# A change to a kernel

A Trainium2 kernel in raw Bass. Each change is traced through the code before it is run; then its result is given, and at the end why.

## The inputs

From the reference program:

~~~python
D_MODEL = 1024
BATCH = 1
SEQ = 512
DEPTH = 2
CHUNK = 64
N_MIXERS = 2
POOL_WINDOWS = (2, 4, 8, 16)
N_POOL_GROUPS = len(POOL_WINDOWS)
POOL_GROUP_DIM = D_MODEL // N_POOL_GROUPS
CONV_WIDTH = 3
D_FF = ((8 * D_MODEL // 3 + 255) // 256) * 256
N_SUB = 3
N_MOD = 3
RMS_EPS = 1e-6
N_POOL_LAYERS = (DEPTH + 1) // 2
N_CONV_LAYERS = DEPTH // 2
DEPTH_2 = 1
D_MIX = D_MODEL
SB_HEADS = 8
SB_HEAD_DIM = 64
D_SB = SB_HEADS * SB_HEAD_DIM
D_RG = D_MIX - D_SB
RG_BLOCKS = 8
RG_BLOCK_DIM = D_RG // RG_BLOCKS
CONV_WIDTH_2 = 4
RG_C = 8.0
D_IN_PROJ = 3 * D_SB + 2 * D_RG
Q_BLOCK = 128
PEER_HEADS = 8
PEER_N_KEYS = 128
PEER_N_EXPERTS = PEER_N_KEYS * PEER_N_KEYS
PEER_D_KEY = 256
PEER_HALF = PEER_D_KEY // 2
PEER_TOPK = 16
TOKEN_CHUNK = 128
EPS = 1e-6
_drawn_inputs = setup_inputs
def setup_inputs(seed=0):
    out = dict(first_inputs(seed))
    for name, value in second_inputs(seed + 1).items():
        if name != "x":
            out[name + "_2"] = value
    return out
def setup_inputs(seed=0):
    import zlib
    import numpy as np
    out = dict(_drawn_inputs(seed))
    spreads = {}
    factors = {'q_norm_2': 5.19,
     'k_norm_2': 5.398,
     'rg_b_a_2': 32.041,
     'rg_b_x_2': 8.0,
     'out_norm_sb_2': 9.241,
     'out_norm_rg_2': 9.088,
     'norm_ffn_2': 9.897}
    for name, (base, spread) in spreads.items():
        noise = np.random.default_rng([zlib.crc32(name.encode()), seed]).standard_normal(out[name].shape)
        drawn = base * np.exp(spread * noise) if base else spread * noise
        out[name] = __import__('jax').numpy.asarray(drawn.astype(out[name].dtype))
    for name, factor in factors.items():
        out[name] = (out[name] * factor).astype(out[name].dtype)
    return out
~~~

## The kernel

This version passes the check below. Parts that the changes do not touch are left out, as marked.

~~~python
import concourse.bass as bass
from concourse import mybir
import numpy as np
F32 = mybir.dt.float32
F32R = mybir.dt.float32r
BF16 = mybir.dt.bfloat16
U32 = mybir.dt.uint32
ALU = mybir.AluOpType
ACT = mybir.ActivationFunctionType
AXX = mybir.AxisListType.X
P = 128
T = 512
D = 1024
KT = D // P
# ... lines 15 to 43 left out
N_SMALL = _at
# ... lines 45 to 87 left out
def build(nc, stream, ada, c_rows, smalls, consts, smalls2, consts2, keys, u_rows, xin, out):
# ... lines 89 to 98 left out
    small = place("small", 96, [P, N_SMALL], F32)
# ... lines 100 to 104 left out
    mean_d = place("mean_d", 99, [P, P], F32)
# ... lines 106 to 209 left out
    psum = [nc.alloc_psum_tensor(f"bank{b}", [P, T], F32) for b in range(8)]
# ... lines 211 to 220 left out
    x_ready = sem("x_ready")
# ... lines 222 to 242 left out
    bank_done = sem("bank_done")
# ... lines 244 to 336 left out
    def S(name, k=0, n=1):
        return small[:, SMALL[name] + k:SMALL[name] + k + n]
# ... lines 339 to 353 left out
    SUB_NORM = {0: 0, 1: 2, 2: 3, 3: 5}
    n_groups = N_GROUPS
    with nc.Block() as block:
        @block.sync
        def _(sp):
            sp.dma_start(small[:, :], smalls).then_inc(const_landed, 16)
            sp.dma_start(mean_d[:, :], consts[:, 0:P]).then_inc(const_landed, 16)
# ... lines 361 to 383 left out
        def _(pool):
# ... lines 385 to 396 left out
            lo_range(0, SEG["up"][0] + LOOK + LEAD_AT[TT])
            def gather(q):
                rows, cell = (u_rows, cell_u) if q < PICKS else (v_rows, cell_v)
                if q >= RING:
                    pool.wait_ge(ring_used, q - RING + 1)
                c = q % PICKS
                pool.indirect_dma_start(ring[:, q % RING, :], None, rows,
                                        bass.IndirectOffsetOnAxis(ap=cell[:, c:c + 1], axis=0)).then_inc(ring_landed[q % RING], 16)
            pool.wait_ge(cells_ready, 1)
            pool.wait_ge(x_stored, 16)
            for q in range(2 * PICKS):
                gather(q)
        @block.scalar
        def _(act):
            def hi(c, i=None, m=0):
                if c >= n_groups:
                    return
                s = c % R
                act.wait_ge(raw_landed[s], at(16 * (c // R + 1), i, 16 * m // R))
                if c >= R:
                    act.wait_ge(pe_groups, at(c - R + 1, i, m))
                act.activation(whi[:, s, :, :], raw[:, s, :, :], ACT.Copy).then_inc(hi_ready, 1)
            def ada_load(c, i=None, m=0):
                s = c % 2
                if c >= 2 * KT + 2:
                    act.wait_ge(ada_used, at(c - 1, i, m))
                src = ada[c] if i is None else ada[bass.ds(i * m + c, 1)].rearrange("a p d -> (a p) d")
                act.dma_start(ada_raw[:, s, :], src).then_inc(ada_landed[s], 16)
            def square(n, k, src=x, t0=0):
                s0 = tiles_before(ALL_NORMS, n)
                if n == 0 and k == 0:
                    act.wait_ge(const_landed, 64)
                elif 0 < n < 8 or n == 10:
                    act.wait_ge(x_ready, KT * (min(n, 8) - 1) + k + 1)
                if s0 + k >= 2:
                    act.wait_ge(sq_used, s0 + k - 1)
                act.activation(sq[:, k % 2, :], src[:, t0 + k, :], ACT.Square).then_inc(sq_ready, 1)
            def norm(n, h_out, src=x, t0=0, squared=0):
                for k in range(squared, NORM_TILES[n]):
                    square(n, k, src, t0)
                act.wait_ge(ms_ready, n + 1)
                act.activation(std[:, :], psum[7][:, :], ACT.Sqrt, bias=S("eps") if n < 7 else S2("eps2")).then_inc(std_ready, 1)
                if h_out is not None:
                    for k in range(NORM_TILES[n]):
                        act.wait_ge(xn_ready, tiles_before(SCALED_NORMS, n) + k + 1)
                        h_out(n, k)
            def h_high(n, k):
                o_k = k + (4 if n == 9 else 0)
                act.activation(hhi[:, o_k, :], h32[:, o_k, :], ACT.Identity, bias=shift_of(n, k)).then_inc(hhi_ready, 1)
            def ffn(q):
                g0 = SEG[f"ffn{q}_in"][0]
                it0 = ADA_AT.get(q)
                def tile(j, i, units=False):
                    g = g0 + 2 * j
                    t = FT * q + j
                    hi(g + LOOK, i, 2 * BODY)
                    hi(g + LOOK + 1, i, 2 * BODY)
                    act.wait_ge(pe_groups, at(g + 1, i, 2 * BODY))
                    if t >= 2:
                        act.wait_ge(u_mul, at(t - 1, i, BODY))
                    act.activation(silu[:, j % 2, :], psum[2 * (j % 2)][:, :], ACT.Silu).then_inc(silu_ready, 1)
                    act.wait_ge(u_mul, at(t + 1, i, BODY))
                    act.activation(uhi[:, j, :] if i is None else uhi[:, bass.ds(i * BODY + j, 1), :].rearrange("p a t -> p (a t)"), u32[:, j % 2, :], ACT.Copy).then_inc(uhi_ready, 1)
                    if units:
                        for k in range(2):
                            ada_load(KT * it0 + 2 * j + k, i, KT)
                for j in range(BODY):
                    tile(j, None, it0 is not None)
                with act.Fori(0, BODIES - 1) as i:
                    for j in range(BODY, 2 * BODY):
                        tile(j, i, it0 is not None)
                for j in range(BODY * BODIES, FT):
                    tile(j, None)
                g1 = SEG[f"ffn{q}_out"][0]
                for half in range(2):
                    c = g1 + half * (FT // 2) + LOOK
                    hi(c)
                    if q == 0:
                        for k in range(4):
                            ada_load(KT * LATE + 4 * half + k)
# ... lines 477 to 482 stand in the diff
            for k in range(KT):
                act.dma_start(first_raw[:, k, :, :], ada[2 * k:2 * k + 2].rearrange("a p d -> p a d")).then_inc(first_landed[k], 16)
            act.wait_ge(cond_landed, 16)
            act.activation(cond_row[:, :], cond_raw[:, :], ACT.Silu).then_inc(cond_ready, 1)
            for k in range(KT):
                square(0, k)
            for c in range(LOOK):
                hi(c)
            norm(0, h_high, squared=KT)
            ffn(0)
            def pool_out(n, k):
                if k == 0:
                    act.wait_ge(coef_ready, 2)
                if k >= 2:
                    act.wait_ge(pool_mixed, k - 1)
                act.activation(pad0[:, k % 2, 16:16 + T], xn[:, k % 2, :], ACT.Identity, bias=shift_of(n, k), scale=scale_of(n, k)).then_inc(pool_h, 1)
                if k >= 1:
                    pool_round(k - 1)
# ... lines 501 to 515 stand in the diff
                hi(g + LOOK, i, 12)
                act.wait_ge(pe_groups, at(g + 1, i, 12))
                if j >= 2:
                    act.wait_ge(cu_ready, at(j - 1, i, 4))
                act.activation(cgate[:, j % 2, :], psum[3 * (j % 2)][:, :], ACT.Copy).then_inc(cgate_ready, 1)
                hi(g + LOOK + 1, i, 12)
                hi(g + LOOK + 2, i, 12)
                act.wait_ge(y32_ready, at(j + 1, i, 4))
                act.activation(yhi[:, j, :], y32[:, j % 2, :], ACT.Copy).then_inc(yhi_ready, 1)
            for j in range(KT):
                conv_tile(j, None)
            g0 = SEG["conv_out"][0]
            for c in range(KT):
                hi(g0 + c + LOOK)
                if c >= 2:
                    square(5, c - 2)
            norm(5, h_high, squared=KT - 2)
            act.wait_ge(mod_ready, 18)
            act.dma_start(small2[:, :], smalls2).then_inc(const2_landed, 16)
            act.dma_start(sq_plain[:, :, :], consts2[:, 0:N_PLAIN, :]).then_inc(const2_landed, 16)
            act.dma_start(round_raw[:, :], consts2[:, N_PLAIN:, :].rearrange("p a n -> p (a n)")).then_inc(const2_landed, 16)
            act.wait_ge(const2_landed, 48)
            act.activation(sq_round[:, :, :].rearrange("p a n -> p (a n)"), round_raw[:, :], ACT.Copy).then_inc(const2_ready, 1)
# ... lines 539 to 545 stand in the diff
                act.wait_ge(xc_ready, c + 1)
                act.activation(xc_hi[:, c, :], xc[:, c, :], ACT.Copy).then_inc(xc_hi_ready, 1)
            act.wait_ge(setup_done, 3)
            for c in range(CT):
                hi(g0 + c + LOOK)
                act.wait_ge(pe_groups, g0 + c + 1)
                if c >= 2:
                    act.wait_ge(xc_ready, c - 1)
                act.activation(xpad[:, c % 2, 8:8 + T], psum[c][:, :], ACT.Copy).then_inc(xpad_ready, 1)
                if c:
                    round_xc(c - 1)
            g0 = SEG["qk"][0]
            def q_std(t):
                act.wait_ge(qms_ready, t + 1)
                if t:
                    act.wait_ge(qrstd_ready, t)
                act.activation(qstd[:, :], psum[6 + t % 2][:, :], ACT.Sqrt, bias=S2("eps2")).then_inc(qstd_ready, 1)
            def q_round(t):
                act.wait_ge(qn_ready, t + 1)
                dst = q_hi if t < CT else k_hi
                act.activation(dst[:, t % CT, :], qn[:, t % 2, :], ACT.Copy).then_inc(qhi_ready, 1)
            for t in range(2 * CT):
                hi(g0 + t + LOOK)
                act.wait_ge(pe_groups, g0 + t + 1)
                if t >= 2:
                    act.wait_ge(qms_ready, t - 1)
                act.activation(qsq[:, t % 2, :], psum[QK_BANK[t % 4]][:, :], ACT.Square).then_inc(qsq_ready, 1)
                if t == 0:
                    round_xc(CT - 1)
                if t:
                    q_std(t - 1)
                if t >= 2:
                    q_round(t - 2)
            q_std(2 * CT - 1)
            q_round(2 * CT - 2)
            q_round(2 * CT - 1)
            hi(SEG["gates"][0] + LOOK)
            act.wait_ge(decay_step, DECAY_STEPS)
            for c in range(CT):
                if c < CT - 1:
                    act.wait_ge(gate_products, c + 1)
                else:
                    act.wait_ge(pe_groups, SEG["gates"][0] + 1)
                b = 2 * (c % 2)
                act.activation(r_gate[:, c, :], psum[b][:, :], ACT.Sigmoid, bias=S2("b_a", c)).then_inc(gates_ready, 1)
                act.activation(i_gate[:, c, :], psum[b + 1][:, :], ACT.Sigmoid, bias=S2("b_x", c)).then_inc(gates_ready, 1)
                act.wait_ge(gates_ready, 2 * c + 2)
                act.activation(tanh_a[:, c, :], r_gate[:, c, :], ACT.Tanh, scale=decay[:, 7, c:c + 1]).then_inc(tanh_ready, 1)
            for c in range(CT):
                act.activation(a_dec[:, c, :], r_gate[:, c, :], ACT.Exp, scale=decay[:, 7, c:c + 1]).then_inc(a_ready, 1)
            for c in range(CT):
                act.wait_ge(rg_neg, c + 1)
                act.activation(r_gate[:, c, :], tanh_a[:, c, :], ACT.Sqrt, scale=-1.0).then_inc(rg_root, 1)
            g0 = SEG["gr"][0]
            for c in range(CT):
                hi(g0 + c + LOOK)
                act.wait_ge(pe_groups, g0 + c + 1)
                act.wait_ge(rg_step, 3 * (c + 1))
                act.activation(xc[:, c, :], psum[4 + c][:, :], ACT.Gelu_apprx_tanh).then_inc(gelu_ready, 1)
            g0 = SEG["v"][0]
            for c in range(CT):
                hi(g0 + c + LOOK)
            act.wait_ge(pe_groups, g0 + CT)
            act.wait_ge(q_ready, 2 * CT)
            act.wait_ge(rg_done, CT)
            for c in range(CT):
                act.activation(v_hi[:, c, :], psum[c][:, :], ACT.Copy).then_inc(vhi_ready, 1)
            act.preload_act_table_set("natural_log_exp_and_others")
            steps = [0]
            def weights(u):
                h, i = UNITS[u]
                n = T - P * i
                act.wait_ge(expo_ready, u + 1)
                if u >= 2:
                    act.wait_ge(w_ready, u - 1)
                act.activation(w32[:, u % 2, 0:n], psum[u % 4][:, 0:n], ACT.Exp).then_inc(w32_ready, 1)
            for u, (h, i) in enumerate(UNITS):
                n = T - P * i
                act.wait_ge(z_ready, u + 1)
                if u >= 2:
# ... lines 626 to 638 left out
            for n, t0 in ((8, 0), (9, CT)):
                norm(n, h_high, o, t0)
# ... lines 641 to 643 left out
            for c in range(KT):
                hi(g0 + c + LOOK)
                if c >= 2:
                    square(10, c - 2)
            norm(10, h_high, squared=KT - 2)
            act.dma_start(x_kept, x[:, :, :]).then_inc(x_stored, 16)
            g0 = SEG["query"][0]
            for t in range(HP):
# ... lines 652 to 656 left out
                if t == 2:
                    act.wait_ge(h_turned, 1)
                    for half in range(2):
                        act.activation(h_row[:, half * T:(half + 1) * T], psum[6 + half][:, :], ACT.Copy).then_inc(h_row_ready, 1)
# ... lines 661 to 690 left out
            def take_rows(c):
                act.wait_ge(hot_used, c + 1)
                for half in range(2):
                    k = TC * (c % CHUNKS) + 4 * half
                    act.activation(spread[:, :, k:k + 4].rearrange("p m t -> p t m"),
                                   psum[2 * (c % 2) + half][:, :].rearrange("p (t m) -> p t m", t=4), ACT.Copy).then_inc(spread_ready, 1)
# ... lines 697 to 762 left out
            for half in range(2):
                act.activation(y[:, 0, half * T:(half + 1) * T], psum[half][:, :], ACT.Copy).then_inc(y0_ready, 1)
# ... lines 765 to 773 left out
        def _(dve):
# ... lines 775 to 781 left out
            def ada_finish(it, i=None, m=0):
                dve.wait_ge(ada_used, at(KT * (it + 1), i, KT * m))
                cols = mod[:, it * KT:(it + 1) * KT] if i is None else mod[:, bass.ds(i * KT + it * KT, KT)]
                bias = S("ada_b", it * KT, KT) if i is None else small[:, bass.ds(i * KT + (SMALL["ada_b"] + it * KT), KT)]
# ... lines 786 to 820 left out
            def ffn(q):
                g0 = SEG[f"ffn{q}_in"][0]
                it0 = ADA_AT.get(q)
                n = SUB_NORM[q]
# ... lines 825 to 855 left out
                for half in range(2):
                    if q == 0:
                        ada_units(KT * LATE + 4 * half, 4)
                    if half:
                        for k in range(4):
                            add_square(n + 1, k)
                    for d in range(4):
                        k = half * 4 + d
                        if d < 3:
                            dve.wait_ge(bank_done, 3 * (2 * q + half) + d + 1)
                        else:
                            dve.wait_ge(pe_groups, g1 + (half + 1) * (FT // 2))
                        dve.scalar_tensor_tensor(x[:, k, :], psum[4 - 4 * half + d][:, :],
                                                 coef[:, 1, n * KT + k:n * KT + k + 1], x[:, k, :],
                                                 ALU.mult, ALU.add).then_inc(x_ready, 1)
# ... lines 871 to 931 left out
            for k in range(KT):
                if k in (0, 4):
                    dve.wait_ge(pe_groups, SEG["pool"][0] + k // 4 + 1)
                dve.scalar_tensor_tensor(x[:, k, :], psum[k][:, :], coef[:, 1, KT + k:KT + k + 1], x[:, k, :],
                                         ALU.mult, ALU.add).then_inc(x_ready, 1)
# ... lines 937 to 972 left out
            for k in range(KT):
                dve.wait_ge(pe_groups, g0 + k + 1)
                dve.scalar_tensor_tensor(x[:, k, :], psum[k][:, :], coef[:, 1, 4 * KT + k:4 * KT + k + 1], x[:, k, :],
                                         ALU.mult, ALU.add).then_inc(x_ready, 1)
# ... lines 977 to 1006 left out
            for k in range(KT):
                dve.scalar_tensor_tensor(x[:, k, :], x[:, k, :], S("final_g", k), rstd[:, :],
                                         ALU.mult, ALU.mult).then_inc(x_ready, 1)
# ... lines 1010 to 1106 left out
            for k in range(KT):
                dve.wait_ge(pe_groups, g0 + k + 1)
                dve.tensor_tensor(x[:, k, :], psum[k][:, :], x[:, k, :], ALU.add).then_inc(x_ready, 1)
# ... lines 1110 to 1120 left out
            def best_keys(t):
                h, half = t // 2, t % 2
                dve.wait_ge(scores_done, t + 1)
                s = [psum[2 + t % 2][:, tt * P:(tt + 1) * P] for tt in range(TT)]
                v, ix = top_v[:, h, half, :, :], top_i[:, h, half, :, :]
# ... lines 1126 to 1170 left out
            def best_pairs(tt):
# ... lines 1172 to 1196 left out
                for half in range(2):
                    sel(dve.tensor_tensor(is_pos[:, :, :, :], iota_b[:, 0:TOP].unsqueeze(1).unsqueeze(1).to_broadcast(grid),
                                          pos_b[:, half, :, :].unsqueeze(3).to_broadcast(grid), ALU.is_equal))
                    seld()
                    sel(dve.tensor_tensor(prod[:, :, :, :], is_pos[:, :, :, :],
                                          top_b[:, :, half, tt, :].unsqueeze(2).to_broadcast(grid), ALU.mult))
                    seld()
                    if half == 0 and tt >= 2:
                        dve.wait_ge(turned, tt - 1)
                    sel(dve.tensor_reduce(chosen[:, half, :].rearrange("p (h r) -> p h r", h=PH), prod[:, :, :, :], AXX, ALU.add))
# ... lines 1207 to 1248 left out
                for k in range(ON_ACT, TC):
                    t = TC * c + k
                    ins = dve.tensor_scalar(hot_w[:, s, k, :], iota_b[:, :], pick_m[:, t:t + 1], pick_w[:, t:t + 1], ALU.is_equal, ALU.mult)
                ins.then_inc(hot_ready, 1)
            for j in range(DT):
                rows(CHUNKS * j)
                for k in range(CHUNKS):
                    if k + 1 < CHUNKS:
                        rows(CHUNKS * j + k + 1)
                    low()
                    dot(1 + k % 2)
                for k in range(GAPS[j] - 4 * (j == DT - 1)):
                    low()
                    dot(2 - (k % 4 == 3))
            down = SEG["down"][0]
            def out_step(m):
                dve.wait_ge(g_landed[m % 4], 16 * (m // 4 + 1))
                dve.wait_ge(a_landed[m % 4], 16 * (m // 4 + 1))
                if m >= 2:
                    dve.wait_ge(we_ready, m - 1)
                dve.tensor_tensor(we32[:, m % 2, :], act_in[:, m % 4, :], g_ring[:, m % 4, :], ALU.mult).then_inc(we_mul, 1)
                if m >= AHEAD:
                    low()
                dve.wait_ge(we_hi_ready, m + 1)
                dve.tensor_tensor(we[:, m % WSLOTS, 1, :], we32[:, m % 2, :], we[:, m % WSLOTS, 0, :].bitcast(F32),
                                  ALU.subtract).then_inc(we_ready, 1)
            def add_row(n=1):
                for q in range(cursor[1], cursor[1] + n):
                    c = q - PICKS
                    dve.wait_ge(ring_landed[q % RING], 16 * (q // RING + 1))
                    dve.wait_ge(ring_used, q)
                    dve.scalar_tensor_tensor(y[:, 0, :], ring[:, q % RING, :], act_w[:, c:c + 1], y[:, 0, :],
                                             ALU.mult, ALU.add).then_inc(ring_used, 1)
                cursor[1] += n
            for k in range(4):
                low()
                dot(2 - (k == 3))
                if k:
                    out_step(k - 1)
            assert cursor == [down + AHEAD, PICKS]
            out_step(3)
            dve.wait_ge(gel_ready, 1)
            dve.tensor_tensor(act_w[:, :], gel[:, :], gain0[:, :], ALU.mult).then_inc(act_w_ready, 1)
            for m in range(4, 8):
                out_step(m)
            dve.wait_ge(y0_ready, 2)
            dve.wait_ge(act_w_ready, 1)
            for m in range(8, NK):
                out_step(m)
                add_row(1 + (m % 15 == 8))
            assert cursor == [n_groups, 2 * PICKS]
            for tt in range(1, TT):
                dve.wait_ge(y_sums, tt)
                dve.tensor_copy(y[:, tt, 0:T], psum[2 * tt][:, :]).then_inc(y_left, 1)
        @block.tensor
        def _(pe):
            def three(bank, s, b, rhi, rlo, start, stop, last=None):
                pe.matmul(bank, whi[:, s, b, :], rhi, start=start, stop=False)
                pe.matmul(bank, whi[:, s, b, :], rlo, start=False, stop=False)
                return pe.matmul(bank, wlo[:, s, b, :], rhi, start=False, stop=stop)
            def row_group(bank, c, i=None, m=0, hi=None, lo=None, first=None, ready=h_ready):
                hi = hhi if hi is None else hi
                lo = hlo if lo is None else lo
                pe.wait_ge(lo_ready, at(c + 1, i, m))
                for k in range(GB):
                    if first is not None:
                        pe.wait_ge(ready, first + k + 1)
                    mm = three(bank, c % R, k, hi[:, k, :], lo[:, k, :], k == 0, k == GB - 1)
                mm.then_inc(pe_groups, 1)
            def first_pair(banks, c, first):
                pe.wait_ge(lo_ready, c + 2)
                for k in range(GB):
                    pe.wait_ge(hhi_ready, first + k + 1)
                    for g in range(2):
                        s = (c + g) % R
                        pe.matmul(banks[g][:, :], whi[:, s, k, :], hhi[:, k, :], start=k == 0, stop=False)
                        pe.matmul(banks[g][:, :], wlo[:, s, k, :], hhi[:, k, :], start=False, stop=False)
                for k in range(GB):
                    pe.wait_ge(h_ready, first + k + 1)
                    for g in range(2):
# ... lines 1329 to 1334 stand in the diff
                pe.matmul(psum[7][:, :], weights, sqsum[:, :], start=True, stop=True).then_inc(ms_ready, 1)
            def ffn(q, h_first):
                g0 = SEG[f"ffn{q}_in"][0]
                def tile(j, i):
                    t = FT * q + j
                    if j >= 2:
                        pe.wait_ge(u_mul, at(t - 1, i, BODY))
                    row_group(psum[2 * (j % 2)][:, :], g0 + 2 * j, i, 2 * BODY)
                    row_group(psum[2 * (j % 2) + 1][:, :], g0 + 2 * j + 1, i, 2 * BODY)
                first_pair(psum[0:2], g0, h_first)
                for j in range(1, BODY):
                    tile(j, None)
                with pe.Fori(0, BODIES - 1) as i:
                    for j in range(BODY, 2 * BODY):
                        tile(j, i)
                for j in range(BODY * BODIES, FT):
                    tile(j, None)
                g1 = SEG[f"ffn{q}_out"][0]
                def out_group(half, f, i):
                    c = g1 + half * (FT // 2) + f
                    pe.wait_ge(lo_ready, at(c + 1, i, 4))
                    pe.wait_ge(u_ready, at(FT * q + 2 * f + 2, i, 8))
                    last = i is None and f == FT // 2 - 1
                    if i is None:
                        tiles = [(uhi[:, 2 * f + a, :], ulo[:, 2 * f + a, :]) for a in range(2)]
                    else:
                        tiles = [[z[:, bass.ds(i * 8 + 2 * f + a, 1), :].rearrange("p a t -> p (a t)") for z in (uhi, ulo)] for a in range(2)]
                    for d in range(4):
                        for a in range(2):
                            mm = three(psum[4 - 4 * half + d][:, :], c % R, a * 4 + d, *tiles[a],
                                       f == 0 and a == 0, last and a == 1)
                        if last and d < 3:
                            mm.then_inc(bank_done, 1)
                    mm.then_inc(pe_groups, 1)
                for half in range(2):
                    if half:
                        pe.wait_ge(u_mul, FT * (q + 1))
                    out_group(half, 0, None)
                    with pe.Fori(0, 2) as i:
                        for f in range(1, 5):
                            out_group(half, f, i)
                    out_group(half, 9, None)
                    out_group(half, 10, None)
            pe.wait_ge(const_landed, 64)
# ... lines 1379 to 1384 stand in the diff
                if g % 2 == 0:
                    pe.wait_ge(lo_ready, c + 1)
                pe.wait_ge(pool_ready, 2 * g + 2)
                for o in range(2):
                    for k in range(2):
                        mm = three(psum[2 * g + o][:, :], c % R, (g % 2) * 4 + o * 2 + k, hhi[:, 2 * g + k, :], hlo[:, 2 * g + k, :],
# ... lines 1391 to 1401 stand in the diff
                for part in range(2 if j == 0 else 0, 3):
                    if j >= 2 and part == 0:
                        pe.wait_ge(y32_ready, j - 1)
                    row_group(psum[3 * (j % 2) + part][:, :], g0 + 3 * j + part)
# ... lines 1406 to 1415 stand in the diff
                row_group(psum[c][:, :], g0 + c)
            g0 = SEG["qk"][0]
            def q_mean(t):
                pe.wait_ge(qsq_ready, t + 1)
                if t >= 2:
                    pe.wait_ge(qstd_ready, t - 1)
                pe.matmul(psum[6 + t % 2][:, :], sq_plain[:, BLK, :], qsq[:, t % 2, :], start=True, stop=True).then_inc(qms_ready, 1)
            for t in range(2 * CT):
                if t >= 4:
                    pe.wait_ge(qn_ready, t - 3)
                elif t >= 2:
                    pe.wait_ge(xpad_ready, t + 1)
                row_group(psum[QK_BANK[t % 4]][:, :], g0 + t)
                if t:
                    q_mean(t - 1)
            q_mean(2 * CT - 1)
            c0 = SEG["gates"][0]
            pe.wait_ge(lo_ready, c0 + 1)
            for c in range(CT):
                if c == 1:
                    pe.wait_ge(qn_ready, 2 * CT)
                pe.wait_ge(xc_lo_ready, c + 1)
                if c >= 2:
                    pe.wait_ge(gates_ready, 2 * c - 2)
                for part in range(2):
                    mm = three(psum[2 * (c % 2) + part][:, :], c0 % R, 2 * c + part, xc_hi[:, c, :], xc_lo[:, c, :], True, True)
                mm.then_inc(gate_products if c < CT - 1 else pe_groups, 1)
            g0 = SEG["gr"][0]
            pe.wait_ge(qn_ready, 2 * CT)
            for c in range(CT):
                row_group(psum[4 + c][:, :], g0 + c)
            g0 = SEG["v"][0]
            pe.wait_ge(gates_ready, 2 * CT)
            for c in range(CT):
                s = (g0 + c) % R
                pe.wait_ge(lo_ready, g0 + c + 1)
                for a in range(2):
                    k = 2 * c + a
                    rh, rl = (w[:, s, 4 * a:4 * a + 4, :].rearrange("p b n -> p (b n)") for w in (whi, wlo))
                    for st in range(CT):
                        cols = slice(st * P, st * P + P)
                        pe.matmul(psum[st][:, :], hhi[:, k, cols], rh, start=k == 0, stop=False)
                        pe.matmul(psum[st][:, :], hlo[:, k, cols], rh, start=False, stop=False)
                        mm = pe.matmul(psum[st][:, :], hhi[:, k, cols], rl, start=False, stop=k == KT - 1)
                mm.then_inc(pe_groups, 1)
            def scores(u):
                h, i = UNITS[u]
                n = T - P * i
                if u >= 4:
                    pe.wait_ge(w32_ready, u - 3)
                r, t = slice(64 * (h % 2), 64 * (h % 2) + 64), h // 2
                out = psum[u % 4][:, 0:n]
                kc, qc = slice(P * i, P * i + P), slice(P * i, T)
                pe.matmul(out, k_hi[r, t, kc], q_hi[r, t, qc], start=True, stop=False)
                pe.matmul(out, k_hi[r, t, kc], q_lo[r, t, qc], start=False, stop=False)
                pe.matmul(out, k_lo[r, t, kc], q_hi[r, t, qc], start=False, stop=True).then_inc(z_ready, 1)
            def exponent(u):
                h, i = UNITS[u]
                pe.wait_ge(l_ready, u + 1)
                for j in range(i, CT):
                    off = P * (j - i)
                    n = T - P * j
                    out = psum[u % 4][:, off:off + n]
                    for part in (l_hi, l_lo):
                        pe.matmul(out, sq_round[:, TRI if j == i else ONES, :], part[:, h % 2, ATT_OFF[j]:ATT_OFF[j] + n],
                                  start=False, stop=False, skip_group_check=True)
                pe.matmul(psum[u % 4][:, 0:P], sq_round[:, IDENT_R, :], sq_round[:, FAR, :],
                          start=False, stop=True, skip_group_check=True).then_inc(expo_ready, 1)
            def weighted(u):
                h, i = UNITS[u]
                n = T - P * i
                pe.wait_ge(w_ready, u + 1)
                if i == CT - 1 and h >= 2:
                    pe.wait_ge(o_ready, h - 1)
                out = psum[4 + h % 2][:, P * i:T]
                fc = slice(P * (h // 2), P * (h // 2) + P)
                pe.matmul(out, v_hi[:, i, fc], w_hi[:, u % 2, 0:n], start=i == CT - 1, stop=False, skip_group_check=True)
                pe.matmul(out, v_hi[:, i, fc], w_lo[:, u % 2, 0:n], start=False, stop=False, skip_group_check=True)
                pe.matmul(out, v_lo[:, i, fc], w_hi[:, u % 2, 0:n], start=False, stop=i == 0, skip_group_check=True).then_inc(pv_done, 1)
            pe.wait_ge(q_ready, 2 * CT)
            pe.wait_ge(const2_ready, 1)
            pe.wait_ge(v_ready, CT)
            pe.wait_ge(rg_out, CT)
            for u in range(len(UNITS) + 3):
                if u < len(UNITS):
                    scores(u)
                if 2 <= u < len(UNITS) + 2:
                    exponent(u - 2)
                if u >= 3:
                    weighted(u - 3)
            mean_square(8)
            mean_square(9)
            g0 = SEG["mix_out"][0]
# ... lines 1509 to 1515 stand in the diff
                    pe.wait_ge(top_step, 5 * TT * (t - 1))
                for tt in range(TT):
                    cols = slice(tt * P, (tt + 1) * P)
                    out = psum[2 + t % 2][:, cols]
                    pe.matmul(out, qt_hi[:, t % 2, cols], key_hi[:, t, :], start=True, stop=False)
                    pe.matmul(out, qt_hi[:, t % 2, cols], key_lo[:, t, :], start=False, stop=False)
                    mm = pe.matmul(out, qt_lo[:, t % 2, cols], key_hi[:, t, :], start=False, stop=True)
                mm.then_inc(scores_done, 1)
            g0 = SEG["query"][0]
            pe.wait_ge(keys_ready, 1)
            first_pair(psum[0:2], g0, tiles_before(SPLIT_NORMS, 10))
            for t in range(HP + 1):
                if t == 2:
                    for k in range(KT):
                        part = psum[6 + k // 4][:, (k % 4) * P:(k % 4 + 1) * P]
                        pe.matmul(part, hhi[:, k, 0:P], sq_round[:, IDENT_R, :], start=k % 4 == 0, stop=False, skip_group_check=True)
                        mm = pe.matmul(part, hlo[:, k, 0:P], sq_round[:, IDENT_R, :], start=False, stop=k % 4 == 3, skip_group_check=True)
                    mm.then_inc(h_turned, 1)
                if 2 <= t < HP:
                    pe.wait_ge(qt_ready, t - 1)
                    row_group(psum[t % 2][:, :], g0 + t)
                if t:
                    keyed_scores(t - 1)
            up = SEG["up"][0]
            def column(m, i):
                if m >= 4:
                    pe.wait_ge(gelu_done, at(m - 3, i, 4))
                elif m == 2:
                    pe.wait_ge(h_row_ready, 2)
                row_group(psum[4 + m % 4][:, 0:TD], up + m, i, 4, hi=hhi[:, :, P:T], lo=hlo[:, :, P:T])
            def columns_run(m0, n):
                if m0 == 0:
                    for m in range(4):
                        column(m, None)
                    m0, n = 4, n - 4
                with pe.Fori(0, n // 4) as i:
                    for m in range(m0, m0 + 4):
                        column(m, i)
            def sums(c):
                s = c % 2
                pe.wait_ge(hot_ready, 2 * (c + 1))
                pe.wait_ge(weights_ready, c + 1)
                if c >= 2:
                    pe.wait_ge(spread_ready, 2 * (c - 1))
                for k in range(TC):
                    out = psum[2 * s + k // 4][:, (k % 4) * P:(k % 4 + 1) * P]
                    mm = pe.matmul(out, hot_n[:, s, k, :], hot_w[:, s, k, :], start=True, stop=True)
                mm.then_inc(hot_used, 1)
            for tt in range(TT):
                columns_run(LEAD_AT[tt], LEADS[tt])
                if tt == 0:
                    continue
                pe.wait_ge(chosen_ready, tt)
                if tt >= 2:
                    pe.wait_ge(pick_step, 3 * (tt - 1))
                for part in range(3):
                    mm = pe.matmul(psum[0][:, part * P:(part + 1) * P], chosen[:, part, :], sq_plain[:, IDENT, :], start=True, stop=True)
                mm.then_inc(turned, 1)
            for j in range(DT):
                for k in range(CHUNKS):
                    column(CHUNK_AT[j] + k, None)
                    sums(CHUNKS * j + k)
                columns_run(CHUNK_AT[j] + CHUNKS, GAPS[j])
            down = SEG["down"][0]
            def turn_x(tt):
                for k in range(KT):
                    mm = pe.matmul(psum[2 * tt + k // 4][:, (k % 4) * P:(k % 4 + 1) * P], x_back[:, k, tt * P:(tt + 1) * P],
                                   sq_plain[:, IDENT, :], start=tt == 0 and k % 4 == 0, stop=tt == 0 and k % 4 == 3, skip_group_check=True)
                if tt == 0:
                    mm.then_inc(x_turned, 1)
            def out_rows(m, i=None):
                c = down + m
                pe.wait_ge(lo_ready, at(c + 1, i, 4))
                pe.wait_ge(we_ready, at(m + 1, i, 4))
                last = m == NK - 1
                for tt in range(1, TT):
                    if m == 0 and tt == 2:
                        pe.wait_ge(gelu_done, NK)
                    toks = slice((tt - 1) * P, tt * P)
                    for half in range(2):
                        rh, rl = (w[:, c % R, 4 * half:4 * half + 4, :].rearrange("p b n -> p (b n)") for w in (whi, wlo))
                        bank = psum[2 * tt + half][:, :]
# ... lines 1598 to 1691 left out
~~~

## The check

Each version is built for the chip and then run in the instruction-level simulator with its race detector on. The run must end, and the outputs must be finite and agree with the reference within bounds. A version can fail by a data race, a semaphore race, a deadlock, NaN or inf, wrong values, a read of memory that it has not written, or a refusal by the build. The simulator fills memory that was never written with NaN and refuses most reads of bytes that still belong to an earlier tile. The race detector takes semaphore waits and drains, with what follows from them, as order. Queue order serves between TensorE's matmuls and transposes, except in the row-tile case below; on another engine it does not order a compute instruction's write after an earlier compute instruction's read, whatever the distance. It also counts as data races, when nothing orders them, two engines on one PSUM bank and 32-partition quadrant, reads included; two matmuls from different row tiles of one tiling mode into one bank and quadrant; and two Pool instructions in which different Q7 cores both read or both write the same 16 partitions, the cores being counted from each operand's start partition. A wait on an engine's compute instruction covers its earlier compute instructions. Most reads of SBUF or PSUM bytes last written under another tensor's name are refused, padding included.

## Change 1, to the kernel above

~~~diff
--- before.py
+++ after.py
@@ -477,6 +477,9 @@
                     with act.Fori(0, 2) as i:
                         for j in range(4):
                             hi(c + 1 + j, i, 4)
+                    if half:
+                        for k in range(4):
+                            square(SUB_NORM[q] + 1, k)
                     hi(c + 9)
                     hi(c + 10)
             act.dma_start(cond_raw[:, :], c_rows).then_inc(cond_landed, 16)
@@ -501,15 +504,15 @@
             def pool_round(k):
                 act.wait_ge(pool_mixed, k + 1)
                 act.activation(hhi[:, k, :], mix32[:, k % 2, :], ACT.Copy).then_inc(pool_hi, 1)
-            norm(1, pool_out)
+            norm(1, pool_out, squared=4)
             pool_round(KT - 1)
             hi(SEG["pool"][0] + LOOK)
             hi(SEG["pool"][0] + LOOK + 1)
             norm(2, h_high)
             ffn(1)
-            norm(3, h_high)
+            norm(3, h_high, squared=4)
             ffn(2)
-            norm(4, h_high)
+            norm(4, h_high, squared=4)
             g0 = SEG["conv_in"][0]
             def conv_tile(j, i):
                 g = g0 + 3 * j
@@ -539,7 +542,7 @@
             act.wait_ge(decay_step, 1)
             act.activation(decay[:, 1, :], decay[:, 0, :], ACT.Exp, scale=-1.0).then_inc(decay_exp, 1)
             ffn(3)
-            norm(6, None)
+            norm(6, None, squared=4)
             norm(7, h_high)
             g0 = SEG["xr"][0]
             def round_xc(c):
@@ -1329,6 +1332,9 @@
                         mm = pe.matmul(banks[g][:, :], whi[:, (c + g) % R, k, :], hlo[:, k, :], start=False, stop=k == GB - 1)
                         if k == GB - 1:
                             mm.then_inc(pe_groups, 1)
+            def keep_busy(count):
+                for _ in range(count):
+                    pe.matmul(psum[6][:, 0:N_SMALL], mean_d[:, :], small[:, :], start=True, stop=True)
             def mean_square(n):
                 pe.wait_ge(sq_used, tiles_before(ALL_NORMS, n) + NORM_TILES[n])
                 weights = sq_plain[:, MEAN_H, :] if n in (8, 9) else mean_d[:, :]
@@ -1379,6 +1385,7 @@
             pe.wait_ge(setup_done, 1)
             mean_square(0)
             ffn(0, 0)
+            keep_busy(8)
             mean_square(1)
             for g in range(4):
                 c = SEG["pool"][0] + g // 2
@@ -1391,11 +1398,18 @@
                                    k == 0, k == 1)
                 if g % 2:
                     mm.then_inc(pe_groups, 1)
+            pe.wait_ge(x_ready, 2 * KT)
+            keep_busy(2)
             mean_square(2)
+            keep_busy(14)
             ffn(1, KT)
+            keep_busy(8)
             mean_square(3)
+            keep_busy(14)
             ffn(2, 2 * KT)
+            keep_busy(8)
             mean_square(4)
+            keep_busy(14)
             g0 = SEG["conv_in"][0]
             first_pair(psum[0:2], g0, 3 * KT)
             for j in range(KT):
@@ -1406,10 +1420,16 @@
             g0 = SEG["conv_out"][0]
             for k in range(KT):
                 row_group(psum[k][:, :], g0 + k, hi=yhi, lo=ylo, first=0 if k == 0 else None, ready=y_ready)
+            pe.wait_ge(x_ready, 4 * KT + KT - 1)
+            keep_busy(4)
             mean_square(5)
+            keep_busy(14)
             ffn(3, 4 * KT)
+            keep_busy(8)
             mean_square(6)
+            keep_busy(30)
             mean_square(7)
+            keep_busy(14)
             g0 = SEG["xr"][0]
             first_pair(psum[0:2], g0, 5 * KT)
             for c in range(2, CT):
@@ -1509,7 +1529,10 @@
             first_pair(psum[0:2], g0, tiles_before(SPLIT_NORMS, 8))
             for k in range(2, KT):
                 row_group(psum[k][:, :], g0 + k)
+            pe.wait_ge(x_ready, 7 * KT + KT - 1)
+            keep_busy(4)
             mean_square(10)
+            keep_busy(14)
             def keyed_scores(t):
                 pe.wait_ge(qt_ready, t + 1)
                 if t >= 2:
~~~

### Trace

1. The diff, hunk by hunk.
   - ACT `ffn`: in half 1, four `square(SUB_NORM[q] + 1, k)` calls go between the `hi` loop and `hi(c + 9)`. They touch `sq`, `x_ready`, `sq_used` and `sq_ready`.
   - ACT norms 1, 3, 4 and 6 get `squared=4`.
   - PE gets `keep_busy(count)`: fp32 matmuls of `mean_d` by `small` into `psum[6][:, 0:N_SMALL]`, with no wait and no increment.
   - PE calls it with 8 after each `ffn`, 14 or 30 after mean squares, and 2 or 4 behind new waits on `x_ready` (16, 39, 63).

2. Are the moved squares the same set? `SUB_NORM` + 1 gives 1, 3, 4, 6 for q = 0..3. `norm(..., squared=4)` then starts at k = 4, so each norm still has eight squares in order 0..7. The ring `sq[:, k % 2, :]` keeps its guard `act.wait_ge(sq_used, s0 + k - 1)`. For n = 1, s0 = 8, and k = 0 waits for 7. Nothing is doubled or skipped.

3. Can the moved squares block? Take q = 1, n = 3. `square(3, k)` waits `x_ready >= 8*2 + k + 1`, which is 17..20. These come from the half 0 updates of DVE, which need the first 11 out groups on PE. Their `hi` calls precede the squares. From k = 2 on, `sq_used` is needed, and DVE runs `add_square(n + 1, k)` for four k at the head of half 1, before it waits on any half 1 bank. ACT and DVE alternate and finish, so there is no cycle.

4. Are the operands of `keep_busy` legal and written? `small` and `mean_d` are both F32 in SBUF. SP loads them with increments of `const_landed`, and PE passes `pe.wait_ge(const_landed, 64)` before the first call. The output is PSUM. The sizes that make up N_SMALL are left out, but `small` stands at 96 and `mean_d` at 99 in `place`, so the width is modest. One matmul output must stay within 512 fp32 columns, and no printed line shows an excess.

5. Who else uses bank 6? In `ffn`, the output banks are `psum[4 - 4*half + d]`: half 0 has banks 4..7 and half 1 has banks 0..3. So DVE reads bank 6 at half 0, d = 2, after `bank_done`. Pool group g = 3 uses banks 6 and 7, and conv_out and mix_out use bank 6 at k = 6. Mean squares use bank 7.

6. The guarded calls. Counts of `x_ready`: ffn(0) 8, pool 16, ffn(1) 24, ffn(2) 32, conv_out 40, ffn(3) 48, final norm 56, mix_out 64. `x_ready >= 16` covers all pool reads. `>= 4*KT + KT - 1` = 39 means k = 6 of conv_out is done, and 63 means k = 6 of mix_out is done. Bank 6 is free in each case.

7. The calls of 14 and 30 follow `mean_square(n)`, which waits for all of that norm's `sq_used`. At norms 1, 3, 4 and 6 this includes k = 4..7, added after the DVE reads of half 0. Later uses of bank 6 by PE are on its own queue: matmuls start and complete in program order, as the Trainium skill's TensorE page states. `q_mean` also starts afresh with `start=True`. These calls close.

8. The calls of 8 directly after `ffn(q)`. Question: what orders the DVE read of `psum[6]` in half 0, d = 2, before this write? In half 1 PE waits only on `u_mul >= FT*(q+1)`, `lo_ready` and `u_ready`. `u_mul` is the tile phase. `u_ready` reaches FT*q + 22 already for the last group of half 0; DVE's d = 2 read waits for that group, so the increment is older than the read. Only `lo_ready` remains, which follows `hi_ready` from ACT.

9. Case q = 0. At half 1 ACT runs `ada_load(KT*LATE + 4 + k)` before its `hi` loop. For k = 3 it waits `ada_used >= KT*LATE + 6`. DVE makes units KT*LATE + 4 and + 5 in `ada_units(KT*LATE + 4, 4)`, after the half 0 updates (the body of `ada_units` is left out; its name and place say DVE increments there). The `hi(c + 1 ...)` calls then carry this order to `lo_ready` and PE. So ffn(0) is apparently covered.

10. Case q = 1: no `ada_load` stands in the half loop. The first ACT wait that depends on the read is the new `square(3, 2)`, with `x_ready >= 19`. It comes after `hi(c)` to `hi(c + 8)`, with c = g1 + 11 + LOOK, so up to group g1 + 19 + LOOK. The last group PE uses in half 1 is g1 + 21. A path exists only if c + 9 = g1 + 20 + LOOK is at most g1 + 21, that is LOOK = 1.

11. What is LOOK? Pool makes the low parts up to `up + LOOK + LEAD_AT[TT]`. DVE then makes one per later column, in total NK - LEAD_AT[TT], counting the four held back by `- 4 * (j == DT - 1)`. That reaches down + LOOK. `assert cursor == [down + AHEAD, PICKS]` is placed after `out_step(0..2)`, and `out_step` adds a `low()` for m >= AHEAD. The final assert requires down + NK after the steps m = 3..NK-1. With AHEAD = 2 the end is 2 + NK - 3 = NK - 1, which fails; AHEAD >= 3 gives NK. Then no `low()` occurs in steps 0..2, and LOOK = AHEAD >= 3.

12. So at q = 1, c + 9 >= g1 + 23, beyond ffn(1). PE reaches `keep_busy(8)` having waited on nothing that follows the DVE read of bank 6. Before the change this gap was harmless: the next write to banks 4..7 came behind `mean_square(3)`, whose `sq_used` wait covers the reads. The new call stands before that wait.

13. Does queue order or distance help? The read is on DVE and the write on TensorE, so only semaphores count. The read is probably over in simulated time, since 11 groups pass in between, yet no wait records it. The pair touches one bank in all four quadrants. The same gap stands after ffn(2) and ffn(3).

14. Could hidden Pool or SP lines close it? Those left-out lines feed the weight stream; nothing printed has them wait on `x_ready` or `sq_used` during an ffn. The PE helper lines for out groups are fully printed.

15. Weighing: squares, counts, operands and the guarded calls hold. The first fault met is the unordered pair in ffn(1): DVE's `scalar_tensor_tensor` read of `psum[6]` against the first `keep_busy(8)` matmul after `ffn(1, KT)`. Values would likely stay right, because the read is probably over before the write and the scratch result is never read after it. The forecast is a data race reported by the detector; the remaining doubt is an ordering in lines left out.

Verdict before the run: it fails with a data race (chance of passing: 18 in 100).

### Result

The version failed with a data race.

~~~text
PsumBankConflict: PSUM bank conflict (core 0): PE WRITE(bank6) and the earlier DVE READ(bank6) both use PSUM bank 6, partitions 0-31, and nothing orders them: the earlier instruction is DVE instruction #446 and engine PE is only synchronized with DVE instructions through #442.
Prior Instruction I-6469 : DVE TensorScalarPtr wait:S[bank_done]>=9 out=[dt.float32@x_52_set+1024:[[4096, 128], [1, 512]]] in=[dt.float32@bank6_set:[[512, 128], [1, 512]], dt.float32@coef_57_set+66:[[96, 128], [1, 1]], dt.float32@x_52_set+1024:[[4096, 128], [1, 512]]] op0=AluOpType.mult reverse0=False op1=AluOpType.add reverse1=False apply_transpose=False is_tensor_scalar_addr=False is_scalar_tensor_tensor=True is_tensor_tensor_scan=False negate_second_output=False  update:S[x_ready]++1
Current Instruction I-13166 :  PE Matmult out=[dt.float32@bank6_set:[[512, 128], [1, 241]]] in=[dt.float32@small_55_set:[[241, 128], [1, 241]], dt.float32@mean_d_61_set:[[128, 128], [1, 128]]] start_tensor_calc=True stop_tensor_calc=True tile_size=(128, 128) tile_position=(0, 0) 
~~~

## Trying a fix

Step 12 found this fault. DVE instruction #446, I-6469, is the q = 1, d = 2 update with `bank_done` at 9; PE, synchronized only through #442, writes bank 6 in I-13166. One wait ending `ffn` serves all four `keep_busy(8)` calls.

~~~diff
--- before.py
+++ after.py
@@ -1382,4 +1382,5 @@
                     out_group(half, 9, None)
                     out_group(half, 10, None)
+                pe.wait_ge(x_ready, KT * SUB_NORM[q] + 3)
             pe.wait_ge(const_landed, 64)
             pe.wait_ge(setup_done, 1)
~~~

The bank 6 reads bring `x_ready` to 3, 19, 27 and 43, exactly the four counts now awaited. DVE increments come in order, and these updates need only half 0 groups, so no deadlock follows. The main remaining risk is the last `keep_busy` before `mean_square(10)`: a left-out placement may reuse the bytes of `small` by then. The scratch results are never read, so a pass is more likely. Chance of passing: 82 in 100.

The patched version passed the check.

The pass confirms that no race on bank 6 remains and that `small` was not refused; it was not run on a chip. The patch cures the fault, giving up only PE running past an `ffn` ahead of that read. The wait at 3 may add nothing, by step 9, and the waits at 27 and 43 were not tested alone. The forecast's "need only half 0 groups" is false: at q = 0 the updates also follow `ada_units`.

## Why change 1 failed

The rule that decides comes from the check: two engines on one PSUM bank and quadrant need an order. The Trainium skill's PSUM page likewise asks for semaphore guards by bank and quadrant. Before the change, the `sq_used` wait in `mean_square` was that guard.

By that page, overlapping accesses on a chip raise `PSUM_COLLISION` and can spoil the read. In PE's queue the eleven groups of half 1 stand between the group that the read waits for and the first filler matmul, so harm is possible but unlikely.

The trace in hindsight. Steps 8, 10 and 12 decided it. One step is worded falsely. Step 3 says "From k = 2 on, `sq_used` is needed", but for n = 3 `s0` is 24, so k = 0 already waits for 23; k = 2, at 25, is the first that needs a square of this norm.

Step 11's LOOK of at least 3 rested on left-out definitions, and step 14 on unseen lines. The failing run settles that no hidden order covered the ffn(1) pair. Step 9's guess about `ada_units` fits, since the report passes over ffn(0), but it is not proved. The gaps that step 13 names after ffn(2) and ffn(3) were not reported by a run of their own; the patched version closes them with the same wait.

To carry over. When matmuls are added to a PSUM bank, find the last access, read or write, by each other engine to that bank and the same 32-partition quadrants. Check that a wait which TensorE passes before the new matmuls, not after them, can be met only once that access is done. The next access by another engine needs an order behind the new matmuls in the same way.
